# A change to a kernel

A Trainium2 kernel in raw Bass. Each change is traced through the code before it is run; then its result is given, and at the end why.

## The inputs

From the reference program:

~~~python
D_MODEL = 1024
BATCH = 1
SEQ = 512
DEPTH = 1
GDN_HEADS = 8
GDN_HEAD_DIM = 128
GDN_WIDTH = GDN_HEADS * GDN_HEAD_DIM
CONV_WIDTH = 4
GDN_CHUNK = 64
FOX_HEADS = 16
FOX_HEAD_DIM = 64
FOX_WIDTH = FOX_HEADS * FOX_HEAD_DIM
FOX_BLOCK = 128
D_FF = -(-8 * D_MODEL // (3 * 256)) * 256
EPS = 1e-6
IN_SPLITS = (
    GDN_WIDTH, GDN_WIDTH, GDN_WIDTH,
    GDN_WIDTH,
    GDN_HEADS, GDN_HEADS,
    FOX_WIDTH, FOX_WIDTH, FOX_WIDTH,
    FOX_HEADS,
    FOX_WIDTH,
    D_MODEL, D_MODEL,
)
D_IN = sum(IN_SPLITS)
kernel_name = "hybrid_gdn_fox_gated_merge"
_drawn_inputs = setup_inputs
def setup_inputs(seed: int = 0) -> dict:
    key = jax.random.key(seed)
    ks = jax.random.split(key, 20)
    f32 = jnp.float32
    def dense(k, fan_in, fan_out):
        return jax.random.normal(k, (DEPTH, fan_in, fan_out), f32) * fan_in ** -0.5
    def gain(k, n):
        return 1.0 + 0.02 * jax.random.normal(k, (DEPTH, n), f32)
    x = jax.random.normal(ks[0], (BATCH, SEQ, D_MODEL), f32)
    dt = jnp.exp(jax.random.uniform(ks[5], (DEPTH, GDN_HEADS), f32,
                                    minval=np.log(1e-3), maxval=np.log(1e-1)))
    return {
        "x": x,
        "norm_mix_w": gain(ks[1], D_MODEL),
        "w_in": dense(ks[2], D_MODEL, D_IN),
        "conv_w": jax.random.normal(ks[3], (DEPTH, CONV_WIDTH, 3 * GDN_WIDTH), f32) * CONV_WIDTH ** -0.5,
        "a_log": jnp.log(jax.random.uniform(ks[4], (DEPTH, GDN_HEADS), f32, minval=1.0, maxval=16.0)),
        "dt_bias": dt + jnp.log(-jnp.expm1(-dt)),
        "gdn_norm_w": gain(ks[6], GDN_HEAD_DIM),
        "fox_f_bias": jax.random.uniform(ks[7], (DEPTH, FOX_HEADS), f32, minval=1.0, maxval=4.0),
        "w_branch_a": dense(ks[8], GDN_WIDTH, D_MODEL),
        "w_branch_b": dense(ks[9], FOX_WIDTH, D_MODEL),
        "w_out": dense(ks[10], D_MODEL, D_MODEL),
        "norm_ffn_w": gain(ks[11], D_MODEL),
        "w_gate": dense(ks[12], D_MODEL, D_FF),
        "w_up": dense(ks[13], D_MODEL, D_FF),
        "w_down": dense(ks[14], D_FF, D_MODEL),
        "norm_final_w": 1.0 + 0.02 * jax.random.normal(ks[15], (D_MODEL,), f32),
    }
def setup_inputs(seed=0):
    import zlib
    import numpy as np
    out = dict(_drawn_inputs(seed))
    spreads = {}
    factors = {'norm_mix_w': 4.354, 'gdn_norm_w': 8.0, 'norm_ffn_w': 13.378, 'norm_final_w': 8.189}
    for name, (base, spread) in spreads.items():
        noise = np.random.default_rng([zlib.crc32(name.encode()), seed]).standard_normal(out[name].shape)
        drawn = base * np.exp(spread * noise) if base else spread * noise
        out[name] = __import__('jax').numpy.asarray(drawn.astype(out[name].dtype))
    for name, factor in factors.items():
        out[name] = (out[name] * factor).astype(out[name].dtype)
    return out
~~~

## The kernel

This version passes the check below. Parts that the changes do not touch are left out, as marked.

~~~python
from contextlib import ExitStack
import concourse.bass as bass
from concourse import mybir
ALU = mybir.AluOpType
ACT = mybir.ActivationFunctionType
AX = mybir.AxisListType
F32 = mybir.dt.float32
F32R = mybir.dt.float32r
BF16 = mybir.dt.bfloat16
P = 128
EPS = 1e-6
NEG = -1e30
def hybrid_block(nc, x, norm_mix_w, w_in, conv_w, a_log, dt_bias, gdn_norm_w, fox_f_bias, w_branch_a,
                 w_branch_b, w_out, norm_ffn_w, w_gate, w_up, w_down, norm_final_w, out):
    _, T, D = x.shape
    DK = gdn_norm_w.shape[1]
    H = a_log.shape[1]
    FH = fox_f_bias.shape[1]
# ... lines 19 to 21 left out
    C = P
    TT, KT, FT = T // P, D // P, F // P
# ... lines 24 to 45 left out
    FILLS = (6, 4, 35, 24, 5, 5, 4, 5, 4, 4, 4)
    LINE = 32
    BS = 16
    NB = P // BS
    with ExitStack() as ctx:
        def sem(name):
            return ctx.enter_context(nc.semaphore(name))
        def keep(name, shape, dt=F32):
            return ctx.enter_context(nc.sbuf_tensor(name, shape, dt))
        h_hi = keep("h_hi", [P, KT, T], F32R)
        h_lo = keep("h_lo", [P, KT, T], F32R)
        raw = keep("raw", [P, 4, UNIT])
        w_hi = keep("w_hi", [P, 2, UNIT], F32R)
        w_lo = keep("w_lo", [P, 2, UNIT], F32R)
        mixT = keep("mixT", [P, KT, T])
        ident = keep("ident", [P, P])
        step = keep("step", [P, 7 * P])
# ... lines 63 to 69 stand in the diff
        mask_b = keep("mask_b", [P, P], BF16)
        half_neg = keep("half_neg", [P, LINE])
        prm = keep("prm", [P, P])
        gate = keep("gate", [P, 2, T])
        tmp = keep("tmp", [P, 2, T])
        ss = keep("ss", [P, LINE])
        ms_half = keep("ms_half", [P, LINE])
        ms = keep("ms", [P, LINE])
        rstd = keep("rstd", [P, LINE])
        with ExitStack() as part:
            def sb(name, shape, dt=F32):
                return part.enter_context(nc.sbuf_tensor(name, shape, dt))
# ... lines 82 to 87 left out
        with ExitStack() as part:
            def sb(name, shape, dt=F32):
                return part.enter_context(nc.sbuf_tensor(name, shape, dt))
            pad_gdn = sb("pad_gdn", [P, LINE])
            qkv = sb("qkv", [P, NCONV, T])
# ... lines 93 to 100 stand in the diff
            Vb = sb("Vb", [P, H, C])
            qk = sb("qk", [P, H, C])
            qkT = sb("qkT", [P, H, C])
            S = sb("S", [P, H, DK])
            Lc = sb("Lc", [P, H, BS])
            Le = sb("Le", [P, H, BS])
            Wb = sb("Wb", [P, H, BS])
            Lq = sb("Lq", [P, H, 2 * BS])
            Em = sb("Em", [P, H, 2 * BS])
            prod = sb("prod", [P, H, BS])
            ofn = sb("ofn", [P, H, C])
            gv = sb("gv", [P, TT, 3 * H])
            gabs = sb("gabs", [P, TT, 3 * H])
            sp = sb("sp", [P, TT, 3 * H])
# ... lines 115 to 121 stand in the diff
            cum = sb("cum", [FH, T])
            ksum = sb("ksum", [P, 2 * H])
            nsum = sb("nsum", [P, 2 * H])
            rn = sb("rn", [P, 2 * H])
            bn = sb("bn", [P, H])
            bn2 = sb("bn2", [P, H])
            c1 = sb("c1", [P, H])
# ... lines 129 to 135 stand in the diff
        with ExitStack() as part:
            def sb(name, shape, dt=F32):
                return part.enter_context(nc.sbuf_tensor(name, shape, dt))
# ... lines 139 to 146 left out
            with ExitStack() as exact:
                probs = exact.enter_context(nc.sbuf_tensor("probs", [P, 2 * NS], F32))
# ... lines 149 to 160 left out
        with ExitStack() as part:
            def sb(name, shape, dt=F32):
                return part.enter_context(nc.sbuf_tensor(name, shape, dt))
# ... lines 164 to 167 left out
        with ExitStack() as part:
            def sb(name, shape, dt=F32):
                return part.enter_context(nc.sbuf_tensor(name, shape, dt))
# ... lines 171 to 178 left out
        ps = ctx.enter_context(nc.psum_tensor("ps", [P, 8, 512], F32))
# ... lines 180 to 186 left out
        consts_ready = sem("consts_ready")
# ... lines 188 to 202 left out
        gate_step = sem("gate_step")
        gate_sums = sem("gate_sums")
        gexp_ready = sem("gexp_ready")
        cum_taken = sem("cum_taken")
        cum_stored = sem("cum_stored")
        conv_seed = sem("conv_seed")
# ... lines 209 to 215 stand in the diff
        norm_sum = sem("norm_sum")
        k_sums = sem("k_sums")
        q_sums = sem("q_sums")
# ... lines 219 to 231 left out
        gm_ready = sem("gm_ready")
        D_done = sem("D_done")
# ... lines 234 to 238 left out
        Kd_ready = sem("Kd_ready")
        Vb_ready = sem("Vb_ready")
        G_done = sem("G_done")
        qk_done = sem("qk_done")
        L_ready = sem("L_ready")
        qk_ready = sem("qk_ready")
        Z_ready = sem("Z_ready")
        qk_turned = sem("qk_turned")
        qkT_ready = sem("qkT_ready")
        Y_done = sem("Y_done")
        Y_ready = sem("Y_ready")
        Zd_done = sem("Zd_done")
        Zd_added = sem("Zd_added")
        T_turned = sem("T_turned")
        T_ready = sem("T_ready")
        ks_done = sem("ks_done")
        qs_done = sem("qs_done")
        X_ready = sem("X_ready")
        qs_ready = sem("qs_ready")
        w_done = sem("w_done")
        w_ready = sem("w_ready")
        qkw_done = sem("qkw_done")
        S_done = sem("S_done")
        o_ready = sem("o_ready")
        S_ready = sem("S_ready")
# ... lines 264 to 333 left out
        def led(s, n):
            return n + LEAD[s]
        block = ctx.enter_context(nc.Block())
        def heads(t):
            return t.unsqueeze(2).broadcast_to([P, t.shape[1], C])
        def half(t, q):
            return t[:, 4 * q:4 * q + 4, :]
        def half_Y(q):
            return Yn[:, 4 * q:4 * q + 4, 0:C // 2]
        def banks(b, n=1):
            return ps[:, b:b + n, :]
        def half_bank(b):
            return ps[:, b, 0:256].rearrange("p (h c) -> p h c", h=4)
        def odd(t, n):
# ... lines 348 to 353 stand in the diff
            return ps[:, b, :].rearrange("p (h c) -> p h c", h=4)
        ROW_AT = {}
        for bank, some in ((4, (1, 2, 3, 4, 5, 6, 7, 8, 10)), (5, (9, 11, 12, 13, 14)), (0, (15,))):
# ... lines 357 to 361 left out
        QUADS = [slice(q, q + 2 * BS) for q in range(0, P, 2 * BS)]
# ... lines 363 to 446 left out
        def _(pool):
            pool.memset(ident[:, :], 0.0).then_inc(consts_ready, 1)
            pool.memset(step[:, :], 1.0).then_inc(consts_ready, 1)
# ... lines 450 to 456 stand in the diff
            pool.memset(wsm[:, :, 32:P], 0.0).then_inc(wsm_zero, 1)
            pool.memset(own_neg[:, 0:NB], -1.0).then_inc(consts_ready, 1)
            pool.wait_ge(consts_ready, 10)
            def select(t, pattern, base, cm, op, fill):
                return pool.affine_select(out=t, in_=t, compare_op=op, fill=fill, base=base, pattern=pattern,
                                          channel_multiplier=cm)
            select(ident[:, :], [[-1, P]], 0, 1, ALU.not_equal, 1.0).then_inc(consts_ready, 1)
            def power(dst, src, n):
                return pool.tensor_tensor(dst, src, half_neg[:, 0:n], ALU.pow)
            def low_part(q, r):
                pool.wait_ge(w_high, 4 * q + r + 1)
                pool.tensor_tensor(w_lo[:, r % 2, :], raw[:, r, :], w_hi[:, r % 2, :], ALU.subtract)\
# ... lines 469 to 478 left out
            select(step[:, :], [[1, 7 * P]], -3 * P, -1, ALU.is_ge, 0.0).then_inc(consts_ready, 1)
            select(after[:, :], [[-1, P]], 0, 1, ALU.is_gt, 0.0).then_inc(consts_ready, 1)
            select(low[:, :], [[-1, P]], 0, 1, ALU.is_ge, 0.0).then_inc(consts_ready, 1)
            tri = tri_neg[:, :].rearrange("p (b j) -> p b j", j=BS)
            select(tri, [[-BS, NB], [-1, BS]], 0, 1, ALU.is_gt, 0.0).then_inc(consts_ready, 1)
            pool.wait_ge(consts_ready, 15)
            select(tri, [[BS, NB], [0, BS]], BS - 1, -1, ALU.is_ge, 0.0).then_inc(consts_ready, 1)
            row_power(2)
            row_power(3)
# ... lines 488 to 501 stand in the diff
            units(QKV0 + 1, NCONV // 4 - 1)
            low_part(GATE0, 0)
            low_part(GATE0, 1)
            def ahead(c, u):
# ... lines 506 to 519 stand in the diff
                pool.wait_ge(k_sums, c + 1)
                power(rn[:, H:2 * H], nsum[:, H:2 * H], H).then_inc(rk_ready, 1)
                pool.wait_ge(E_masked, c + 1)
                pool.wait_ge(row_step, c * 3 + 2)
                pool.tensor_tensor(Eb[:, :, :], E[:, :, :], heads(bn2[:, :]), ALU.mult).then_inc(Eb_ready, 1)
# ... lines 525 to 570 left out
        def _(act):
            def high_part(q, r, first=False):
# ... lines 573 to 575 left out
                act.activation(w_hi[:, r % 2, :], raw[:, r, :], ACT.Copy).then_inc(w_high, 1)
# ... lines 577 to 618 left out
            act.wait_ge(gate_sums, 2)
            act.activation(cum[:, :], ps[0:FH, 6, :], ACT.Copy).then_inc(cum_taken, 1)
# ... lines 621 to 625 left out
            act.wait_ge(gate_sums, 2)
# ... lines 627 to 629 left out
            def decay(c):
                act.wait_ge(D_done, c * 2 + 2)
# ... lines 632 to 638 left out
            def fill_done(c, u):
                q, r = GATE0 + (c * FILL + u) // 4, (c * FILL + u) % 4
                high_ahead(q, r)
                act.wait_ge(unit_done, 4 * q + r + 1)
                s = gate_stored[u % 2]
                act.wait_ge(s, led(s, c * (16 * FILL // 2) + 16 * (u // 2)))
                act.activation(gate[:, u % 2, :], ps[:, 6 + u % 2, :], ACT.Copy if u >= 2 else ACT.Silu)\
                    .then_inc(fill_taken, 1)
                act.wait_ge(fill_taken, led(fill_taken, c * FILL + u + 1))
                act.dma_start(gate_dram[u // 2, c * 2 + u % 2], gate[:, u % 2, :]).then_inc(s, 16)
            def chunk(c):
                if c > 0:
                    o_out(c - 1)
                for a in range(2):
                    act.wait_ge(k_turned, c * 2 + a + 1)
                    act.activation(half(Tm, a), bank4(a), ACT.Square).then_inc(k_squared, 1)
                for a in range(2):
                    act.wait_ge(q_turned, c * 2 + a + 1)
                    act.activation(half(qk, a), bank4(2 + a), ACT.Square).then_inc(q_squared, 1)
                if c > 0:
                    fill_done(c - 1, 5)
                fill_done(c, 0)
                for a in range(2):
                    act.wait_ge(qk_turned, c * 2 + a + 1)
                    act.activation(half(qkT, a), bank4(2 + a), ACT.Copy).then_inc(qkT_ready, 1)
                fill_done(c, 1)
                act.wait_ge(W_done, c + 1)
# ... lines 666 to 677 stand in the diff
                        .then_inc(T_ready, 1)
                for a in range(2):
                    act.wait_ge(Y_done, c * 6 + 4 + a + 1)
                    act.activation(half_Y(a)[0:64], half_bank(2 + a)[0:64], ACT.Copy, scale=-1.0)\
                        .then_inc(Y_ready, 1)
                for a in range(2):
                    act.wait_ge(Zd_done, c * 6 + 4 + a + 1)
# ... lines 685 to 692 stand in the diff
                    act.wait_ge(w_done, led(w_done, c * 2 + a + 1))
                    act.activation(half(w, a), bank4(2 + a), ACT.Copy).then_inc(w_ready, 1)
                act.wait_ge(o_ready, led(o_ready, c * 2 + 2))
# ... lines 696 to 698 left out
                fill_done(c, 4)
                if c == TT - 1:
                    fill_done(c, 5)
# ... lines 702 to 705 left out
            def fox(i, products, attention):
# ... lines 707 to 718 left out
                if products:
# ... lines 720 to 723 left out
                    act.activation(vT[:, :], ps[:, 0, :], ACT.Copy).then_inc(v_taken, 1)
# ... lines 725 to 731 left out
                if products:
# ... lines 733 to 739 left out
                    for h in range(2):
                        for v in range(2):
                            act.activation(k2[v * FD:(v + 1) * FD, h, :], ps[h * FD:(h + 1) * FD, 2, :],
                                           ACT.Copy).then_inc(k_taken, 1)
# ... lines 744 to 817 left out
        def _(dve):
            def copy(dst, src):
                return dve.tensor_copy(dst, src)
# ... lines 821 to 849 left out
            copy(wsm_hi[:, :, :], wsm[:, :, :]).then_inc(wsm_high, 1)
            dve.wait_ge(consts_ready, 11)
# ... lines 852 to 856 left out
            def conv(q, r):
                dve.wait_ge(conv_seed, q * 4 + r + 1)
                for n in range(1, TAPS):
                    if n > 1:
                        dve.wait_ge(conv_tap, q * 12 + 3 * r + n - 1)
                    dve.scalar_tensor_tensor(
                        out=cv[:, r % 2, n:T], in0=ps[:, r, 0:T - n],
                        scalar=prm[:, bass.ds(q * 4 + ((TAPS - 1 - n) * NCONV + r), 1)],
                        in1=cv[:, r % 2, n:T], op0=ALU.mult, op1=ALU.add).then_inc(conv_tap, 1)
# ... lines 866 to 870 left out
            for r in range(4):
                conv(1, r)
                if r == 0:
                    dve.wait_ge(small_back, 1)
                    dve.tensor_tensor(gv[:, :, 0:H], small[:, :, 0:H],
                                      bias_dt[:, :].unsqueeze(1).broadcast_to([P, TT, H]), ALU.add)\
                        .then_inc(small_taken, 1)
                    dve.scalar_tensor_tensor(out=gv[:, :, H:3 * H], in0=small[:, :, 2 * H:32], scalar=-1.0,
                                             in1=bias_ff[:, :].unsqueeze(1).broadcast_to([P, TT, FH]),
                                             op0=ALU.mult, op1=ALU.subtract).then_inc(small_taken, 1)
                    copy(gb[:, :, :], small[:, :, H:2 * H]).then_inc(small_taken, 1)
                if r == 2:
                    dve.wait_ge(gate_exp, 5)
                    dve.scalar_tensor_tensor(out=sp[:, :, :], in0=gv[:, :, :], scalar=0.0, in1=gabs[:, :, :],
                                             op0=ALU.max, op1=ALU.add).then_inc(gate_step, 1)
                    dve.tensor_scalar(gb[:, :, :], gb[:, :, :], 1.0, None, ALU.add).then_inc(gate_step, 1)
                    dve.wait_ge(gate_step, 2)
                    dve.reciprocal(beta[:, :].rearrange("p (t h) -> p t h", t=TT), gb[:, :, :])\
                        .then_inc(gate_step, 1)
                    dve.scalar_tensor_tensor(out=g[:, :].rearrange("p (t h) -> p t h", t=TT),
# ... lines 891 to 902 stand in the diff
            dve.wait_ge(gexp_ready, 1)
            dve.wait_ge(conv_out, NCONV)
            def decay_cut(c):
                dve.wait_ge(E_exp, c + 1)
                for q in QUADS:
                    dve.tensor_tensor(Em[q, :, :], E[q, :, q], tri32[q].unsqueeze(1).broadcast_to([2 * BS, H, 2 * BS]),
                                      ALU.mult).then_inc(E_cut, 1)
            def wide(t, shape):
                return t.unsqueeze(1).broadcast_to(shape)
            STEPS = 2 * (BS - 1)
            def chunk(c):
# ... lines 914 to 922 stand in the diff
                dve.wait_ge(q_squared, c * 2 + 2)
                dve.tensor_reduce(ksum[:, 0:H], qk[:, :, :], AX.X, ALU.add).then_inc(norm_sum, 1)
                dve.wait_ge(norm_sum, c * 2 + 2)
                dve.tensor_scalar(nsum[:, 0:H], ksum[:, 0:H], EPS, None, ALU.add).then_inc(q_sums, 1)
                dve.tensor_scalar(Wb[:, :, :], wide(eye[:, 0:BS], [P, H, BS]), -1.0, None, ALU.mult)\
# ... lines 928 to 933 left out
                dve.scalar_tensor_tensor(out=c1[:, :], in0=bn2[:, :], scalar=-1.0, in1=gexp[:, 0, hc],
# ... lines 935 to 938 left out
                for a in range(2):
                    dve.wait_ge(v_turned, c * 2 + a + 1)
                    dve.tensor_tensor(half(Vb, a), bank4(4 + a), heads(bn[:, 4 * a:4 * a + 4]), ALU.mult)\
                        .then_inc(Vb_ready, 1)
# ... lines 943 to 948 left out
                for a in range(2):
                    dve.tensor_tensor(half(L, a), bank4(2 + a), half(Eb, a), ALU.mult).then_inc(L_ready, 1)
                dve.wait_ge(Lq_ready, c * 4 + 4)
                dve.tensor_tensor(Lc[:, :, :], Lq[:, :, 0:BS], Lq[:, :, BS:2 * BS], ALU.add).then_inc(Lc_step, 1)
# ... lines 953 to 956 left out
                for a in range(2):
                    dve.wait_ge(qk_done, c * 2 + a + 1)
                    dve.tensor_tensor(half(qk, a), bank4(a), half(E, a), ALU.mult).then_inc(qk_ready, 1)
                dve.wait_ge(Lc_step, c * 2 + 2)
                dve.wait_ge(Vb_ready, c * 2 + 2)
                def spread(row):
                    dve.stream_shuffle(ROW_AT[row], Le[:, :, 0:row + 1],
                                       [lane // BS * BS + row for lane in range(2 * BS)]).then_inc(rows_made, 1)
# ... lines 965 to 967 left out
                for row in range(1, BS):
                    at = step0 + 2 * (row - 1)
                    dve.wait_ge(rows_made, c * (BS - 1) + row)
                    dve.wait_ge(fs_step, at)
                    dve.tensor_tensor(prod[:, :, 0:row + 1], ROW_AT[row], Wb[:, :, 0:row + 1], ALU.mult)\
                        .then_inc(fs_step, 1)
                    if row + 2 < BS:
                        spread(row + 2)
                    dve.wait_ge(fs_step, at + 1)
                    dve.tensor_reduce(Wb[:, :, row:row + 1].rearrange("p h o -> p (h o)"), prod[:, :, 0:row + 1],
                                      AX.X, ALU.add).then_inc(fs_step, 1)
                dve.wait_ge(fs_step, step0 + STEPS)
                dve.sem_inc(W_done, 1)
# ... lines 981 to 1010 stand in the diff
                                             in1=bank4(4 + h // 4)[:, h % 4, :], op0=ALU.mult,
                                             op1=ALU.add).then_inc(S_ready, 1)
                dve.wait_ge(rq_ready, c + 1)
                dve.wait_ge(o_squared, c + 1)
                dve.tensor_reduce(oss[:, :], ofn[:, :, :], AX.X, ALU.add).then_inc(o_summed, 1)
# ... lines 1016 to 1020 left out
                dve.tensor_scalar(oss[:, :], oss[:, :], 1.0 / (DK * DK), EPS, ALU.mult, ALU.add)\
# ... lines 1022 to 1026 left out
                dve.wait_ge(o_ready, led(o_ready, c * 2 + 2))
                dve.tensor_tensor(ofn[:, :, :], o[:, :, :], heads(osc[:, :]), ALU.mult).then_inc(of_ready, 1)
# ... lines 1029 to 1033 left out
            def fox(i, products, attention):
                if attention:
# ... lines 1036 to 1057 left out
                    dve.tensor_scalar(efo, efo, 1.0, None, ALU.add).then_inc(fo_step, 1)
                    dve.wait_ge(fo_step, 2 * i - 1)
                    dve.reciprocal(efo, efo).then_inc(fo_step, 1)
                if products:
                    dve.wait_ge(q_taken, 2 * i + 2)
                    for h in range(2):
                        dve.scalar_tensor_tensor(out=q2[FD:P, h, :], in0=ps[h * FD:(h + 1) * FD, 1, :],
                                                 scalar=FD ** -0.5, in1=q2[0:FD, h, :].bitcast(F32),
                                                 op0=ALU.mult, op1=ALU.subtract).then_inc(q_ready, 1)
# ... lines 1067 to 1174 left out
        def _(pe):
            def turn(dst, src):
                return pe.transpose(dst, src, ident[:src.shape[0], :src.shape[0]])
            def turn_rows():
                for t in range(TT):
                    pe.wait_ge(x_scaled, t + 1)
                    for k in range(KT):
                        if (t, k) == (0, KT - 1):
                            pe.wait_ge(prm_ready, 1)
                        last = turn(ps[:, k, t * P:(t + 1) * P], xn[:, t, k * P:(k + 1) * P])
                        if t == TT - 1:
                            last.then_inc(x_turned, 1)
# ... lines 1187 to 1193 left out
            def unit(q, r, hi, lo, tasks=(), last_input=None, at=None):
# ... lines 1195 to 1197 left out
                for n in range(len(PASSES)):
# ... lines 1199 to 1202 left out
                    last = product(r, slot(r), (hi, lo), n)
                last.then_inc(unit_done, 1)
                for task in tasks:
                    task()
            pe.wait_ge(consts_ready, 11)
            pe.wait_ge(prm_loaded, 64)
            turn(ps[:, 7, 0:NPRM], prm_rows[0:NPRM, :]).then_inc(prm_turned, 1)
# ... lines 1210 to 1213 left out
            def first_conv(r, lag):
# ... lines 1215 to 1219 left out
                for at, n in enumerate(order):
# ... lines 1221 to 1225 left out
                    last = pe.matmul(ps[:, r, :], slot(r)[wl][k], (h_hi, h_lo)[xl][:, k, :], start=(at == 0),
                                     stop=(at == len(order) - 1))
                last.then_inc(unit_done, 1)
# ... lines 1229 to 1234 left out
            for n in range(len(PASSES)):
                last = product(4, small_w, (h_hi, h_lo), n)
            last.then_inc(small_unit, 1)
            for r in range(4):
                conv(1, r)
                if r == 0:
                    pe.wait_ge(small_copied, 1)
# ... lines 1242 to 1248 stand in the diff
            last.then_inc(gate_sums, 1)
            for t in range(TT):
                last = pe.matmul(ps[0:FH, 6, :], sp[:, t, H:3 * H], step[:, (3 - t) * P:(3 - t) * P + T],
                                 start=(t == 0), stop=(t == TT - 1))
            last.then_inc(gate_sums, 1)
            with pe.Fori(2, NCONV // 4) as i:
                for r in range(4):
                    conv(i, r)
            pe.wait_ge(cum_taken, 1)
# ... lines 1258 to 1267 stand in the diff
                def qT(n):
                    return qkv[:, n, cols]
                def kT(n):
                    return qkv[:, H + n, cols]
                def vT_(n):
                    return qkv[:, 2 * H + n, cols]
                def fill(m):
                    for _ in range(m):
                        u, n = divmod(at[0], len(PASSES))
                        nn = c * FILL + u
                        q, r = GATE0 + nn // 4, nn % 4
                        if n == 0:
                            pe.wait_ge(w_low, 4 * q + r + 1)
                            pe.wait_ge(fill_taken, led(fill_taken, c * FILL + u - 1))
                        last = product(6 + u % 2, slot(r), (h_hi, h_lo), n)
                        if n == len(PASSES) - 1:
                            last.then_inc(unit_done, 1)
                        at[0] += 1
                def per_head(a, do, sem_):
                    for h in range(4):
                        last = do(h, 4 * a + h)
                    last.then_inc(sem_, 1)
# ... lines 1290 to 1292 left out
                for a in range(2):
                    per_head(a, lambda h, n: turn(bank4(a)[:, h, :], kT(n)), k_turned)
                pe.wait_ge(S_ready, led(S_ready, c * 8))
                for a in range(2):
                    per_head(a, lambda h, n: turn(bank4(4 + a)[:, h, :], vT_(n)), v_turned)
                pe.wait_ge(oT_ready, led(oT_ready, c * 2))
                for a in range(2):
                    per_head(a, lambda h, n: turn(bank4(2 + a)[:, h, :], qT(n)), q_turned)
                fill(FILLS[0])
                pe.wait_ge(q_squared, c * 2 + 2)
                for a in range(2):
# ... lines 1304 to 1310 stand in the diff
                pe.wait_ge(L_ready, c * 2 + 2)
                for a in range(2):
                    pe.wait_ge(qk_ready, c * 2 + a + 1)
                    per_head(a, lambda h, n: turn(bank4(2 + a)[:, h, :], qk[:, n, :]), qk_turned)
                fill(FILLS[3])
                pe.wait_ge(Z_left, c * (NB // 2) + NB // 2)
# ... lines 1317 to 1341 stand in the diff
                fill(FILLS[6])
                for a in range(2):
                    pe.wait_ge(T_ready, c * 6 + 4 + a + 1)
                    pe.wait_ge(Y_ready, c * 6 + 4 + a + 1)
# ... lines 1346 to 1366 stand in the diff
                    pe.wait_ge(o_ready, led(o_ready, c * 2 + 2))
                    decay(c + 1)
                fill(FILL * len(PASSES) - at[0])
            def o_turns(c):
                pe.wait_ge(of_ready, led(of_ready, c + 1))
                for a in range(2):
                    for h in range(4):
                        last = turn(bank4(2 + a)[:, h, :], ofn[:, 4 * a + h, :])
                    last.then_inc(of_turned, 1)
# ... lines 1376 to 1381 left out
            def fox(i, products, attention):
# ... lines 1383 to 1400 left out
                def probs_turn(h):
                    def go():
# ... lines 1403 to 1407 left out
                        for bank, parts in TURNED:
                            for k, col in parts:
                                for b in range(k, TT):
                                    s = START[h * TT + b] + k * P
                                    last = turn(ps[:, bank, col + (b - k) * P:col + (b - k + 1) * P], probs[:, s:s + P])
                            last.then_inc(probs_turned, 1)
                    return go
                def values(h):
                    def go():
# ... lines 1417 to 1419 left out
                        for k in range(TT):
                            s, n = h * NS + KSTART[k], (TT - k) * P
                            for at, half_p in enumerate((pT_hi, pT_lo)):
                                last = pe.matmul(ps[:, 7 - h, k * P:T], v2[:, k, h, :], half_p[:, s:s + n],
# ... lines 1424 to 1426 left out
                def v_turn():
                    pe.wait_ge(v_taken, i + 1)
                    for b in range(TT):
                        last = turn(ps[:, 5, b * P:(b + 1) * P], vT[:, b * P:(b + 1) * P])
# ... lines 1431 to 1473 left out
            def x2_turn(j):
                def go():
# ... lines 1476 to 1478 left out
                    for t in range(TT):
                        last = turn(ps[:, 4 + t, j % 4 * P:(j % 4 + 1) * P], x2T[:, j, t * P:(t + 1) * P])
# ... lines 1481 to 1507 left out
            def down(k):
# ... lines 1509 to 1515 left out
                for at, (t, n, p) in enumerate(order):
# ... lines 1517 to 1519 left out
                    last = pe.matmul(ps[:, 2 * t + n, :], xt[:, k, t * P:(t + 1) * P],
# ... lines 1521 to 1554 left out
~~~

## The check

Each version is built for the chip and then run in the instruction-level simulator with its race detector on. The run must end, and the outputs must be finite and agree with the reference within bounds. A version can fail by a data race, a semaphore race, a deadlock, NaN or inf, wrong values, a read of memory that it has not written, or a refusal by the build. The simulator fills memory that was never written with NaN and refuses most reads of bytes that still belong to an earlier tile.

## Change 1, to the kernel above

~~~diff
--- before.py
+++ after.py
@@ -63,7 +63,7 @@
         after = keep("after", [P, P])
         low = keep("low", [P, P])
         tri_neg = keep("tri_neg", [P, P])
-        blk_neg = keep("blk_neg", [P, 2, P // 2])
+        blk_neg = keep("blk_neg", [P, P // 2])
         eye = keep("eye", [P, LINE])
         own_neg = keep("own_neg", [P, 5 * LINE])
         ident_b = keep("ident_b", [P, P], BF16)
@@ -93,8 +93,11 @@
             o = sb("o", [P, H, C])
             Tm = sb("Tm", [P, H, C])
             Zm = sb("Zm", [P, H, C])
-            gm = sb("gm", [P, H, C])
-            E = sb("E", [P, H, C])
+            with ExitStack() as masks:
+                Eb = masks.enter_context(nc.sbuf_tensor("Eb", [P, H, C], F32))
+                E = masks.enter_context(nc.sbuf_tensor("E", [P, H, C], F32))
+            gm_hi = sb("gm_hi", [P, H, C], F32R)
+            gm_lo = sb("gm_lo", [P, H, C], F32R)
             L = sb("L", [P, H, C])
             Yn = sb("Yn", [P, H, C])
             Kd = sb("Kd", [P, H, C])
@@ -115,7 +118,10 @@
             gb = sb("gb", [P, TT, H])
             beta = sb("beta", [P, TT * H])
             g = sb("g", [P, TT * H])
+            g_hi = sb("g_hi", [P, TT * H], F32R)
+            g_lo = sb("g_lo", [P, TT * H], F32R)
             gexp = sb("gexp", [P, 3, TT * H])
+            upto = sb("upto", [P, P], F32R)
             bias_dt = sb("bias_dt", [P, H])
             bias_ff = sb("bias_ff", [P, FH])
             alog = sb("alog", [P, H])
@@ -129,7 +135,6 @@
             oss = sb("oss", [P, H])
             osc = sb("osc", [P, H])
             cv = tmp
-            Eb = gm
             X = Yn
             w = Tm
             smT = Kd[0:32, 0:4, :].rearrange("p a n -> p (a n)")
@@ -209,7 +214,7 @@
         conv_tap = sem("conv_tap")
         conv_bank = sem("conv_bank")
         conv_out = sem("conv_out")
-        state_zero = sem("state_zero")
+        g_split = sem("g_split")
         q_turned = sem("q_turned")
         k_squared = sem("k_squared")
         q_squared = sem("q_squared")
@@ -348,6 +353,11 @@
             if len(t.shape) == 3:
                 return t.rearrange("p h (r two s) -> p h r two s", two=2, s=2 << n)[:, :, :, 1, :]
             return t.rearrange("p (r two s) -> p r two s", two=2, s=2 << n)[:, :, 1, :]
+        PAIRS = [(slice(r, r + 2 * BS), slice(r + 2 * BS, r + 4 * BS)) for r in (0, P // 2)]
+        def pair_bank(b):
+            return ps[0:2 * BS, b, 0:2 * BS * H].rearrange("p (h c) -> p h c", h=H)
+        def pair_cols(t, r):
+            return t[0:2 * BS, :, 2 * BS * r:2 * BS * r + 2 * BS]
         def odd_like(t, n):
             return t.rearrange("p (r s) -> p r s", s=2 << n)
         def bank4(b):
@@ -450,7 +460,7 @@
             pool.memset(after[:, :], 1.0).then_inc(consts_ready, 1)
             pool.memset(low[:, :], 1.0).then_inc(consts_ready, 1)
             pool.memset(tri_neg[:, :], -1.0).then_inc(consts_ready, 1)
-            pool.memset(blk_neg[:, :, :], -1.0).then_inc(consts_ready, 1)
+            pool.memset(blk_neg[:, :], -1.0).then_inc(consts_ready, 1)
             pool.memset(ident_b[:, :], 0.0).then_inc(consts_ready, 1)
             pool.memset(mask_b[:, :], 0.0).then_inc(consts_ready, 1)
             pool.memset(half_neg[:, :], -0.5).then_inc(consts_ready, 1)
@@ -488,14 +498,12 @@
             low_part(QKV0, 0)
             select(ident_b[:, :], [[-1, P]], 0, 1, ALU.not_equal, 1.0).then_inc(consts_ready, 1)
             select(mask_b[:, :], [[-1, P]], 0, 1, ALU.is_ge, NEG).then_inc(consts_ready, 1)
-            for n in range(2):
-                s = BS << n
-                v = blk_neg[:, n, :].rearrange("p (r s) -> p r s", s=s)
-                select(v, [[-2 * s, P // (2 * s)], [0, s]], 0, 1, ALU.is_ge, 0.0).then_inc(consts_ready, 1)
-                pool.wait_ge(consts_ready, 19 + 2 * n)
-                select(v, [[2 * s, P // (2 * s)], [0, s]], s - 1, -1, ALU.is_ge, 0.0).then_inc(consts_ready, 1)
+            v = blk_neg[:, :].rearrange("p (r s) -> p r s", s=BS)
+            select(v, [[-2 * BS, P // (2 * BS)], [0, BS]], 0, 1, ALU.is_ge, 0.0).then_inc(consts_ready, 1)
+            pool.wait_ge(consts_ready, 19)
+            select(v, [[2 * BS, P // (2 * BS)], [0, BS]], BS - 1, -1, ALU.is_ge, 0.0).then_inc(consts_ready, 1)
             select(own_neg[:, 0:NB], [[-BS, NB]], 0, 1, ALU.is_ge, 0.0).then_inc(consts_ready, 1)
-            pool.wait_ge(consts_ready, 23)
+            pool.wait_ge(consts_ready, 21)
             select(own_neg[:, 0:NB], [[BS, NB]], BS - 1, -1, ALU.is_ge, 0.0).then_inc(consts_ready, 1)
             for r in range(1, 4):
                 low_part(QKV0, r)
@@ -506,14 +514,17 @@
                 n = c * FILL + u + 2
                 low_part(GATE0 + n // 4, n % 4)
             def decay_rows(c):
-                pool.wait_ge(L_ready, 2 * c)
-                pool.tensor_tensor(gm[:, :, :], after[:, :].unsqueeze(1).broadcast_to([P, H, C]),
-                                   heads(g[:, c * H:c * H + H]), ALU.mult).then_inc(gm_ready, 1)
+                if c > 0:
+                    pool.wait_ge(L_ready, 2 * c)
+                    pool.wait_ge(qk_ready, 2 * c)
+                for rows, half_g in ((gm_hi, g_hi), (gm_lo, g_lo)):
+                    pool.tensor_tensor(rows[:, :, :], after[:, :].unsqueeze(1).broadcast_to([P, H, C]),
+                                       heads(half_g[:, c * H:c * H + H].bitcast(F32)), ALU.mult).then_inc(gm_ready, 1)
             def decay_mask(c):
                 pool.wait_ge(E_cut, 4 * c + 4)
                 pool.tensor_tensor(E[:, :, :], E[:, :, :], low[:, :].unsqueeze(1).broadcast_to([P, H, C]),
                                    ALU.mult).then_inc(E_masked, 1)
-            pool.wait_ge(gate_sums, 2)
+            pool.wait_ge(g_split, 3)
             decay_rows(0)
             decay_mask(0)
             for c in range(TT):
@@ -666,12 +677,13 @@
                 for b in range(NB // 2, NB):
                     act.activation(Zm[:, :, b * BS:(b + 1) * BS], Wb[:, :, :], ACT.Copy,
                                    scale=own_neg[:, b:b + 1]).then_inc(Z_right, 1)
-                for n in range(2):
-                    for a in range(2):
-                        act.wait_ge(T_turned, c * 6 + 2 * n + a + 1)
-                        act.activation(half(Tm, a), bank4(4 + a), ACT.Copy).then_inc(T_ready, 1)
-                    if n == 0:
-                        fill_done(c, 2)
+                for a in range(2):
+                    act.wait_ge(T_turned, c * 6 + a + 1)
+                    act.activation(half(Tm, a), bank4(4 + a), ACT.Copy).then_inc(T_ready, 1)
+                fill_done(c, 2)
+                for r in range(2):
+                    act.wait_ge(T_turned, c * 6 + 2 + r + 1)
+                    act.activation(pair_cols(Tm, r), pair_bank(4 + r), ACT.Copy).then_inc(T_ready, 1)
                 for a in range(2):
                     act.wait_ge(T_turned, c * 6 + 4 + a + 1)
                     act.activation(half(Tm, a)[0:64, :, 0:64], bank4(4 + a)[0:64, :, 0:64], ACT.Copy)\
@@ -685,8 +697,8 @@
                     act.activation(half(Zm, a)[0:64, :, 64:P], half_bank(4 + a)[0:64], ACT.Copy)\
                         .then_inc(Z_ready, 1)
                 fill_done(c, 3)
-                for h in range(H):
-                    act.wait_ge(qs_done, c * 2 + h // 4 + 1)
+                for h in range(H if c > 0 else 0):
+                    act.wait_ge(qs_done, c * 2 - 2 + h // 4 + 1)
                     act.activation(o[:, h, :], bank4(4 + h // 4)[:, h % 4, :], ACT.Copy,
                                    scale=gexp[:, 0, c * H + h:c * H + h + 1]).then_inc(qs_ready, 1)
                 for a in range(2):
@@ -891,12 +903,17 @@
                                              in0=sp[:, :, 0:H], scalar=-1.0,
                                              in1=alog[:, :].unsqueeze(1).broadcast_to([P, TT, H]),
                                              op0=ALU.mult, op1=ALU.mult).then_inc(gate_step, 1)
+                    dve.wait_ge(gate_step, 4)
+                    copy(g_hi[:, :], g[:, :]).then_inc(g_split, 1)
+                    dve.wait_ge(g_split, 1)
+                    dve.tensor_tensor(g_lo[:, :], g[:, :], g_hi[:, :].bitcast(F32), ALU.subtract)\
+                        .then_inc(g_split, 1)
+                    dve.wait_ge(consts_ready, 22)
+                    copy(upto[:, :], step[:, 3 * P:4 * P]).then_inc(g_split, 1)
             with dve.Fori(2, NCONV // 4) as i:
                 for r in range(4):
                     conv(i, r)
-            dve.memset(S[:, :, :], 0.0).then_inc(state_zero, 1)
-            dve.wait_ge(state_zero, 1)
-            dve.wait_ge(consts_ready, 24)
+            dve.wait_ge(consts_ready, 22)
             dve.tensor_reduce(tri32, tri_neg[:, :].rearrange("p (q j) -> p j q", q=4), AX.X, ALU.add)\
                 .then_inc(eye_ready, 1)
             dve.wait_ge(eye_ready, 2)
@@ -914,9 +931,10 @@
                 hc = slice(c * H, c * H + H)
                 for a in range(2):
                     dve.wait_ge(k_squared, c * 2 + a + 1)
-                    dve.tensor_tensor(half(Kd, a), bank4(a),
-                                      heads(gexp[:, 1, c * H + 4 * a:c * H + 4 * a + 4]), ALU.mult)\
-                        .then_inc(Kd_ready, 1)
+                    if c < TT - 1:
+                        dve.tensor_tensor(half(Kd, a), bank4(a),
+                                          heads(gexp[:, 1, c * H + 4 * a:c * H + 4 * a + 4]), ALU.mult)\
+                            .then_inc(Kd_ready, 1)
                 dve.tensor_reduce(ksum[:, H:2 * H], Tm[:, :, :], AX.X, ALU.add).then_inc(norm_sum, 1)
                 dve.wait_ge(norm_sum, c * 2 + 1)
                 dve.tensor_scalar(nsum[:, H:2 * H], ksum[:, H:2 * H], EPS, None, ALU.add).then_inc(k_sums, 1)
@@ -981,30 +999,40 @@
                 for b in range(NB // 2):
                     dve.tensor_scalar(Zm[:, :, b * BS:(b + 1) * BS], Wb[:, :, :], own_neg[:, b:b + 1], None, ALU.mult)\
                         .then_inc(Z_left, 1)
-                for n in range(2):
-                    v = n + 3
-                    for a in range(2):
-                        dve.wait_ge(Y_done, c * 6 + 2 * n + a + 1)
-                        dve.tensor_tensor(half_Y(a), half_bank(2 + a), blk_neg[:, n:n + 1, :]
-                                          .broadcast_to([P, 4, C // 2]), ALU.mult).then_inc(Y_ready, 1)
-                    for a in range(2):
-                        dve.wait_ge(Zd_done, c * 6 + 2 * n + a + 1)
-                        z = odd(half(Zm, a), v)
-                        dve.tensor_tensor(z, z, half_bank(a).rearrange("p h (r s) -> p h r s", s=2 << v),
-                                          ALU.add).then_inc(Zd_added, 1)
+                for a in range(2):
+                    dve.wait_ge(Y_done, c * 6 + a + 1)
+                    dve.tensor_tensor(half_Y(a), half_bank(2 + a), wide(blk_neg[:, :], [P, 4, C // 2]), ALU.mult)\
+                        .then_inc(Y_ready, 1)
+                for a in range(2):
+                    dve.wait_ge(Zd_done, c * 6 + a + 1)
+                    z = odd(half(Zm, a), 3)
+                    dve.tensor_tensor(z, z, half_bank(a).rearrange("p h (r s) -> p h r s", s=2 * BS),
+                                      ALU.add).then_inc(Zd_added, 1)
+                for r in range(2):
+                    dve.wait_ge(Y_done, c * 6 + 2 + r + 1)
+                    dve.tensor_scalar(pair_cols(Yn, r), pair_bank(2 + r), -1.0, None, ALU.mult).then_inc(Y_ready, 1)
+                for r, (left, right) in enumerate(PAIRS):
+                    dve.wait_ge(Zd_done, c * 6 + 2 + r + 1)
+                    copy(Zm[left, :, right], pair_bank(r)).then_inc(Zd_added, 1)
                 dve.wait_ge(Vb_ready, c * 2 + 2)
                 dve.wait_ge(row_step, c * 3 + 3)
                 dve.wait_ge(Zd_done, c * 6 + 6)
-                for h in range(H):
-                    dve.wait_ge(ks_done, c * 2 + h // 4 + 1)
+                for h in range(H if c > 0 else 0):
+                    dve.wait_ge(ks_done, c * 2 - 2 + h // 4 + 1)
                     dve.scalar_tensor_tensor(out=X[:, h, :], in0=bank4(h // 4)[:, h % 4, :],
                                              scalar=c1[:, h:h + 1], in1=Vb[:, h, :], op0=ALU.mult,
                                              op1=ALU.add).then_inc(X_ready, 1)
                 for a in range(2):
                     dve.wait_ge(qkw_done, c * 2 + a + 1)
-                    dve.wait_ge(qs_ready, c * 8 + 4 * a + 4)
+                    if c == 0:
+                        copy(half(o, a), bank4(a)).then_inc(o_ready, 1)
+                        continue
+                    dve.wait_ge(qs_ready, c * 8 - 8 + 4 * a + 4)
                     dve.tensor_tensor(half(o, a), half(o, a), bank4(a), ALU.add).then_inc(o_ready, 1)
-                for h in range(H):
+                for a in range(2 if c == 0 else 0):
+                    dve.wait_ge(S_done, a + 1)
+                    copy(half(S, a), bank4(4 + a)).then_inc(S_ready, 4)
+                for h in range(H if 0 < c < TT - 1 else 0):
                     dve.wait_ge(S_done, c * 2 + h // 4 + 1)
                     dve.scalar_tensor_tensor(out=S[:, h, :], in0=S[:, h, :],
                                              scalar=gexp[:, 2, c * H + h:c * H + h + 1],
@@ -1242,7 +1270,7 @@
                     for t in range(TT):
                         last = turn(ps[:, 5, t * 32:(t + 1) * 32], smT[:, t * P:(t + 1) * P])
                     last.then_inc(small_back, 1)
-            pe.wait_ge(consts_ready, 24)
+            pe.wait_ge(consts_ready, 22)
             pe.wait_ge(gate_step, 4)
             for n, lhs in enumerate((step[:, 3 * P:4 * P], after[:, :], step[:, 4 * P:5 * P])):
                 last = pe.matmul(ps[:, 5, n * TT * H:(n + 1) * TT * H], lhs, g[:, :], start=True, stop=True)
@@ -1258,10 +1286,12 @@
             def mm(dst, lhs, rhs):
                 return pe.matmul(dst, lhs, rhs, start=True, stop=True)
             def decay(c):
-                pe.wait_ge(gm_ready, c + 1)
-                for a in range(2):
-                    mm(ps[:, a, :], step[:, 3 * P:4 * P], half(gm, a).rearrange("p h c -> p (h c)"))\
-                        .then_inc(D_done, 1)
+                pe.wait_ge(gm_ready, 2 * c + 2)
+                for a in range(2):
+                    for rows in (gm_hi, gm_lo):
+                        last = pe.matmul(ps[:, a, :], upto[:, :], half(rows, a).rearrange("p h c -> p (h c)"),
+                                         start=(rows is gm_hi), stop=(rows is gm_lo))
+                    last.then_inc(D_done, 1)
             def chunk(c):
                 cols = slice(c * C, c * C + C)
                 at = [0]
@@ -1304,7 +1334,8 @@
                     per_head(a, lambda h, n: mm(bank4(2 + a)[:, h, :], kT(n), kT(n)), G_done)
                 fill(FILLS[1])
                 pe.wait_ge(k_squared, c * 2 + 2)
-                pe.wait_ge(Kd_ready, c * 2 + 2)
+                if c < TT - 1:
+                    pe.wait_ge(Kd_ready, c * 2 + 2)
                 for a in range(2):
                     per_head(a, lambda h, n: mm(bank4(a)[:, h, :], qT(n), kT(n)), qk_done)
                 fill(FILLS[2])
@@ -1317,25 +1348,38 @@
                 pe.wait_ge(Z_right, c * (NB // 2) + NB // 2)
                 for a in range(2):
                     per_head(a, lambda h, n: turn(bank4(4 + a)[:, h, :], Zm[:, n, :]), T_turned)
-                for n in range(2):
-                    v = n + 3
-                    for a in range(2):
-                        if n == 0:
-                            pe.wait_ge(qkT_ready, c * 2 + a + 1)
-                        per_head(a, lambda h, m: mm(odd_like(half_bank(2 + a)[:, h, :], v), L[:, m, :],
-                                                    odd(Zm[:, m, :], v)), Y_done)
-                    fill(FILLS[4])
-                    for a in range(2):
-                        pe.wait_ge(Y_ready, c * 6 + 2 * n + a + 1)
-                        pe.wait_ge(T_ready, c * 6 + 2 * n + a + 1)
-                        per_head(a, lambda h, m: mm(half_bank(a)[:, h, :], Tm[:, m, :], Yn[:, m, 0:C // 2]), Zd_done)
-                    fill(FILLS[5])
-                    for a in range(2):
-                        pe.wait_ge(Zd_added, c * 4 + 2 * n + a + 1)
-                        if n == 0:
-                            per_head(a, lambda h, m: turn(bank4(4 + a)[:, h, :], Zm[:, m, :]), T_turned)
-                        else:
-                            per_head(a, lambda h, m: turn(bank4(4 + a)[0:64, h, 0:64], Zm[0:64, m, 0:64]), T_turned)
+                for a in range(2):
+                    pe.wait_ge(qkT_ready, c * 2 + a + 1)
+                    per_head(a, lambda h, m: mm(odd_like(half_bank(2 + a)[:, h, :], 3), L[:, m, :], odd(Zm[:, m, :], 3)),
+                             Y_done)
+                fill(FILLS[4])
+                for a in range(2):
+                    pe.wait_ge(Y_ready, c * 6 + a + 1)
+                    pe.wait_ge(T_ready, c * 6 + a + 1)
+                    per_head(a, lambda h, m: mm(half_bank(a)[:, h, :], Tm[:, m, :], Yn[:, m, 0:C // 2]), Zd_done)
+                fill(FILLS[5])
+                def pair(r, do, sem_):
+                    left, right = PAIRS[r]
+                    for m in range(H):
+                        last = do(m, left, right)
+                    last.then_inc(sem_, 1)
+                pe.wait_ge(Zd_added, c * 4 + 2)
+                for r in range(2):
+                    pair(r, lambda m, left, right: pe.transpose(pair_bank(4 + r)[:, m, :], Zm[left, m, left],
+                                                                ident[left, left]), T_turned)
+                for r in range(2):
+                    pair(r, lambda m, left, right: mm(pair_bank(2 + r)[:, m, :], L[right, m, left],
+                                                      Zm[right, m, right]), Y_done)
+                fill(FILLS[4])
+                for r in range(2):
+                    pe.wait_ge(Y_ready, c * 6 + 2 + r + 1)
+                    pe.wait_ge(T_ready, c * 6 + 2 + r + 1)
+                    pair(r, lambda m, left, right: mm(pair_bank(r)[:, m, :], pair_cols(Tm, r)[:, m, :],
+                                                      pair_cols(Yn, r)[:, m, :]), Zd_done)
+                fill(FILLS[5])
+                pe.wait_ge(Zd_added, c * 4 + 4)
+                for a in range(2):
+                    per_head(a, lambda h, m: turn(bank4(4 + a)[0:64, h, 0:64], Zm[0:64, m, 0:64]), T_turned)
                 for a in range(2):
                     per_head(a, lambda h, n: mm(half_bank(2 + a)[0:64, h, :], L[64:P, n, 0:64], Zm[64:P, n, 64:P]),
                              Y_done)
@@ -1346,21 +1390,28 @@
                     per_head(a, lambda h, n: mm(half_bank(4 + a)[0:64, h, :], Tm[0:64, n, 0:64],
                                                 Yn[0:64, n, 0:C // 2]), Zd_done)
                 fill(FILLS[7])
-                for a in range(2):
-                    per_head(a, lambda h, n: mm(bank4(a)[:, h, :], kT(n), S[:, n, :]), ks_done)
+                if c > 0:
+                    for a in range(2):
+                        per_head(a, lambda h, n: mm(bank4(a)[:, h, :], kT(n), S[:, n, :]), ks_done)
                 pe.wait_ge(Z_ready, c * 2 + 2)
-                for a in range(2):
-                    per_head(a, lambda h, n: mm(bank4(4 + a)[:, h, :], qT(n), S[:, n, :]), qs_done)
+                if c > 0:
+                    for a in range(2):
+                        per_head(a, lambda h, n: mm(bank4(4 + a)[:, h, :], qT(n), S[:, n, :]), qs_done)
                 fill(FILLS[8])
                 for a in range(2):
-                    pe.wait_ge(X_ready, led(X_ready, c * 8 + 4 * a + 4))
-                    per_head(a, lambda h, n: mm(bank4(2 + a)[:, h, :], Zm[:, n, :], X[:, n, :]), w_done)
+                    if c > 0:
+                        pe.wait_ge(X_ready, led(X_ready, c * 8 - 8 + 4 * a + 4))
+                    else:
+                        pe.wait_ge(Vb_ready, 2)
+                    rhs = X if c > 0 else Vb
+                    per_head(a, lambda h, n: mm(bank4(2 + a)[:, h, :], Zm[:, n, :], rhs[:, n, :]), w_done)
                 fill(FILLS[9])
                 for a in range(2):
                     pe.wait_ge(w_ready, c * 2 + a + 1)
                     per_head(a, lambda h, n: mm(bank4(a)[:, h, :], qkT[:, n, :], w[:, n, :]), qkw_done)
-                for a in range(2):
-                    pe.wait_ge(qs_ready, c * 8 + 4 * a + 4)
+                for a in range(2 if c < TT - 1 else 0):
+                    if c > 0:
+                        pe.wait_ge(qs_ready, c * 8 - 8 + 4 * a + 4)
                     per_head(a, lambda h, n: mm(bank4(4 + a)[:, h, :], Kd[:, n, :], w[:, n, :]), S_done)
                 fill(FILLS[10])
                 if c < TT - 1:
~~~

### Trace

1. Hunks in order.
- `blk_neg` becomes [P, 64]. `gm`, `E` become a closed scope `masks` holding `Eb`, `E`, followed by `gm_hi`, `gm_lo` (F32R).
- New `g_hi`, `g_lo`, `upto`; alias `Eb = gm` gone. `state_zero` replaced by `g_split`.
- New helpers `PAIRS`, `pair_bank`, `pair_cols`.
- Pool: one blk_neg pass, `consts_ready` total changes; `decay_rows` writes two buffers and waits `qk_ready`.
- ACT: second merge level by pairs; `qs_ready` only for c > 0.
- DVE: the g split, no S memset, Kd skipped in the last chunk, merge levels rewritten, X only for c > 0, o and S copied at c = 0, no S update in the last chunk.
- PE: F32R decay, pair products and turns in banks 0 to 5, ks/qs skipped at c = 0, S product skipped at c = 3.

2. Constants. Memsets give 10, ident 11, step/after/low/tri 15, second tri 16, ident_b 17, mask_b 18. The first blk_neg select gives 19, the wait is 19, the second gives 20, own_neg 21, wait 21, then 22. All three printed waits for the end (PE, and DVE twice) say 22. The counts agree.

3. Does `gm_hi`/`gm_lo` over `Eb`/`E` clash? If the closed scope's space is reused in order, gm_hi lies on Eb and gm_lo on E, each 4096 bytes per partition. In chunk c the pool writes both after `L_ready` 2c and `qk_ready` 2c: the last readers of Eb (L) and E (qk) are then done. PE reads both and increments D_done only after the second pass of each half. ACT waits `D_done, c * 2 + 2` before the exp over gm_lo. The pool writes Eb only after `E_masked`, behind that exp. Ordered. Whether `qk_ready` could hold the pool back from work DVE needs before qk depends on the unprinted place of `decay_rows(c + 1)`.

4. The g split. gate_step: sp 1, gb 2, beta 3, g 4; DVE waits 4, copies g_hi (g_split 1), waits 1, writes g_lo (2), copies upto (3) after consts_ready 22. Pool waits 3. PE waits `gm_ready, 2 * c + 2`; two pool increments per chunk give 2, 4, 6, 8. upto is ordered through the pool. The accumulation starts on gm_hi and stops on gm_lo in one bank of 512 columns, one group at a time there. This closes.

5. First merge level on DVE, new text:
`z = odd(half(Zm, a), 3)` and
`dve.tensor_tensor(z, z, half_bank(a).rearrange("p h (r s) -> p h r s", s=2 * BS), ALU.add)`.
`odd` for a three-dimensional operand rearranges with `s=2 << n`; for n = 3 that is 16. Zm's half is [128, 4, 128], so (r two s) is 4 x 2 x 16, and index 1 of `two` leaves z = [128, 4, 4, 16].
`half_bank(a)` is [128, 4, 64]. With `BS = 16`, s = 32, so the in1 operand is [128, 4, 2, 32]. The removed line used `s=2 << v` with v = 3, which is 16 and gave [128, 4, 4, 16].
The new operand shapes differ: (4, 16) against (2, 32).

6. Could it be harmless? Both hold 64 elements per head, and the PSUM side is contiguous, so a flattened stream would pair the same elements. The question is whether the builder compares shapes. The kernel's own style speaks for it: `odd_like(half_bank(2 + a)[:, h, :], 3)` splits a contiguous 64-column output into [4, 16] only to match `odd(Zm...)`, and the old rearrange of half_bank had the same sole purpose. beta is viewed as (t h) to match gb. The Trainium skill does not say what the builder checks. An elementwise operation on [.., 4, 16] and [.., 2, 32] does not broadcast either. A refusal while the kernel is traced is the likely outcome.

7. Rest of level one. Y: blk_neg broadcast to [P, 4, 64] matches half_Y. T_turned c*6+1, 2; Y_ready 1, 2; Zd_done 1, 2; Zd_added 1, 2. These close.

8. Pair level. Left/right are 0:32/32:64 and 64:96/96:128. `pair_bank(b)` is [32, 8, 32], 256 columns, inside one bank. Turns go to bank 4+r, after T_ready 1 and 2 emptied banks 4 and 5. Y products from partitions 32 and 96 go to different banks 2 and 3, so no two row tiles share a bank in flight. Zd reads Tm and Yn on 0:32, columns 32r on. T_ready 3, 4 and Y_ready 3, 4 are waited. The copy into `Zm[left, :, right]` is [32, 8, 32] on both sides. Level three starts after Zd_added 4 and uses T_turned 5, 6. All counts close.

9. Chunk 0 without a state. w products wait Vb_ready 2 and Z_ready 2; bank 2+a was emptied by Y_ready 5, 6. qkw goes to banks 0, 1, whose last reader was Zd_added 4. `copy(half(o, a), bank4(a))` waits qkw_done. S products reach banks 4, 5 after Z_ready 2. S is copied after S_done 1, 2, so the missing memset leaves no unwritten read: at c = 1 PE waits `led(S_ready, 8)`, and two increments of 4 give 8.

10. Is an increment of 4 on a DVE instruction legal? The Trainium skill's key constraints say compute semaphores increment by 1. That is a second, weaker ground for a refusal; no printed line shows another compute increment above 1.

11. Later chunks. c = 1: ks_done waits 1, 2; qs_ready 4, 8; X_ready led 4, 8; S_done 3, 4. c = 3: qs_done waits 5, 6; no S_done, no Kd; PE skips the Kd_ready wait. bank a is still guarded by k_squared 8. decay(c+1) waits o_ready, which covers the bank 0/1 reads. These close. Whether an unprinted line waits for old totals cannot be told.

12. Space grows by 256 (g_hi, g_lo) + 512 (upto) - 256 (blk_neg) = 512 bytes per partition, small; the total cannot be formed.

13. Ranking. The shape disagreement in step 5 is met on every schedule while the program is being built, ahead of any simulation. The increment of 4 follows. No race or missing write was found in the printed lines. The forecast is a refusal by the build, with the remaining chance that the builder counts only elements, in which case the result would be right.

Verdict before the run: the build refuses it (chance of passing: 36 in 100).

### Result

The version passed the check. It also gave the right result on a Trainium2 chip.

## Why change 1 passed

A near version failed with a data race:

~~~text
PsumBankConflict: PSUM bank conflict (core 0): PE WRITE(ps) and the earlier PE WRITE(ps) both use PSUM bank 4, partitions 0-31, and nothing orders them: the earlier instruction is PE instruction #800 and engine PE is only synchronized with PE instructions through #790. PSUM collision: two Tensor Engine matmuls from different row tiles (stationary operands at SBUF partitions 0 and 64, tiling mode 32x128) write the same PSUM bank quadrant (partitions 0-31 and 0-31) without ordering. The PE array runs different row tiles of one tiling mode concurrently; on trn2 this is NRT error 1004 (PSUM_COLLISION) at 4 or more fp32 columns per matmul and silently wrong sums at 1-2 columns.
[cut]
~~~

From that version to this one (the hunks that bear on the fault; 2 others are left out):

~~~diff
--- before.py
+++ after.py
@@ -354,6 +354,9 @@
                 return t.rearrange("p h (r two s) -> p h r two s", two=2, s=2 << n)[:, :, :, 1, :]
             return t.rearrange("p (r two s) -> p r two s", two=2, s=2 << n)[:, :, 1, :]
-        PAIRS = [(slice(r, r + 2 * BS), slice(r + 2 * BS, r + 4 * BS), slice(r // 2, r // 2 + 2 * BS))
-                 for r in (0, P // 2)]
+        PAIRS = [(slice(r, r + 2 * BS), slice(r + 2 * BS, r + 4 * BS)) for r in (0, P // 2)]
+        def pair_bank(b):
+            return ps[0:2 * BS, b, 0:2 * BS * H].rearrange("p (h c) -> p h c", h=H)
+        def pair_cols(t, r):
+            return t[0:2 * BS, :, 2 * BS * r:2 * BS * r + 2 * BS]
         def odd_like(t, n):
             return t.rearrange("p (r s) -> p r s", s=2 << n)
@@ -1359,24 +1359,25 @@
                     per_head(a, lambda h, m: mm(half_bank(a)[:, h, :], Tm[:, m, :], Yn[:, m, 0:C // 2]), Zd_done)
                 fill(FILLS[5])
-                def pairs(do):
-                    for left, right, at in PAIRS:
-                        last = do(left, right, at)
-                    return last
-                for a in range(2):
-                    pe.wait_ge(Zd_added, c * 6 + a + 1)
-                    per_head(a, lambda h, m: pairs(lambda left, right, at: pe.transpose(
-                        bank4(4 + a)[0:2 * BS, h, at], Zm[left, m, left], ident[left, left])), T_turned)
-                for a in range(2):
-                    per_head(a, lambda h, m: pairs(lambda left, right, at: mm(
-                        half_bank(2 + a)[0:2 * BS, h, at], L[right, m, left], Zm[right, m, right])), Y_done)
+                def pair(r, do, sem_):
+                    left, right = PAIRS[r]
+                    for m in range(H):
+                        last = do(m, left, right)
+                    last.then_inc(sem_, 1)
+                pe.wait_ge(Zd_added, c * 4 + 2)
+                for r in range(2):
+                    pair(r, lambda m, left, right: pe.transpose(pair_bank(4 + r)[:, m, :], Zm[left, m, left],
+                                                                ident[left, left]), T_turned)
+                for r in range(2):
+                    pair(r, lambda m, left, right: mm(pair_bank(2 + r)[:, m, :], L[right, m, left],
+                                                      Zm[right, m, right]), Y_done)
                 fill(FILLS[4])
-                for a in range(2):
-                    pe.wait_ge(Y_ready, c * 6 + 2 + a + 1)
-                    pe.wait_ge(T_ready, c * 6 + 2 + a + 1)
-                    per_head(a, lambda h, m: pairs(lambda left, right, at: mm(
-                        half_bank(a)[0:2 * BS, h, at], Tm[0:2 * BS, m, at], Yn[0:2 * BS, m, at])), Zd_done)
+                for r in range(2):
+                    pe.wait_ge(Y_ready, c * 6 + 2 + r + 1)
+                    pe.wait_ge(T_ready, c * 6 + 2 + r + 1)
+                    pair(r, lambda m, left, right: mm(pair_bank(r)[:, m, :], pair_cols(Tm, r)[:, m, :],
+                                                      pair_cols(Yn, r)[:, m, :]), Zd_done)
                 fill(FILLS[5])
-                for a in range(2):
-                    pe.wait_ge(Zd_added, c * 6 + 2 + 2 * a + 2)
+                pe.wait_ge(Zd_added, c * 4 + 4)
+                for a in range(2):
                     per_head(a, lambda h, m: turn(bank4(4 + a)[0:64, h, 0:64], Zm[0:64, m, 0:64]), T_turned)
                 for a in range(2):
~~~

The easiest place to break was the pair level, where blocks at SBUF partitions 0 and 64 (turns) and 32 and 96 (Y products) all send their results to PSUM partitions 0-31. The Trainium skill's PSUM page states the deciding rule: different row tiles may not access one PSUM bank at the same time. The message applies it per bank quadrant.

The near version wrote both turns of a head into one bank: `bank4(4 + a)[0:2 * BS, h, at], Zm[left, m, left]`, with `left` starting at 0 and then 64 and no wait between. The message names bank 4, partitions 0-31, stationary operands at 0 and 64. Its Y products, from 32 and 96, shared bank 2+a in the same way. That pair is not in the message.

Here `pair_bank(4 + r)` and `pair_bank(2 + r)` tie the bank to r. Each row tile has its own bank, and `ps[0:2 * BS, b, 0:2 * BS * H]` is 256 columns, inside one bank. The Zd products may follow each other freely, since `pair_cols` puts both operands on partitions 0-31. Reuse of the banks is ordered: T_ready 2 and Y_ready 2 come before the pair writes to banks 4, 5 and 2, 3, and `pe.wait_ge(Zd_added, c * 4 + 2)` covers banks 0 and 1.

The trace in hindsight. Step 6 went wrong. Step 5 counted correctly: `odd(half(Zm, a), 3)` is [128, 4, 4, 16] and the `s=2 * BS` view is [128, 4, 2, 32]. Step 6 then took a builder shape check as likely, on the strength of style elsewhere (`odd_like`, the beta view), while writing that the skill does not say. Its own opening held the better evidence: 64 elements per head on both sides, in the same order, with the PSUM side contiguous. The run shows that the builder accepts this and the values are right.

Step 10 read "compute semaphores by 1" as a ground for refusal. `.then_inc(S_ready, 4)` passed the build, the simulator and the chip, and twice 4 meets the wait of 8, as step 9 counted. The wording of that constraint is stricter than this result.

Step 8 reached the real risk and closed it correctly. Step 13 ranked a guess about the builder above it. The byte sum in step 12 and the counts in steps 9 and 11 hold.

To carry over. When small matmuls or transposes from different start partitions are packed into the same output partitions with nothing to order them, check that each row tile has its own PSUM bank. Two views of one elementwise operation that split the same contiguous elements differently, with equal counts and order, are no fault on the evidence of this run.
